# Loading the token-major copy of x in column pieces on the scalar queue, and the waits of the sum-of-squares pass that reads it

A Trainium2 kernel in raw Bass, reviewed for correctness before it was run.

## The reference

~~~python
import jax, jax.numpy as jnp
from jax import lax
import numpy as np
import math
D_MODEL = 2048
BATCH = 1
SEQ = 256
DEPTH = 1
CHUNK = 64
QUERY_BLOCK = 128
SB_HEADS = 8
SB_HEAD_DIM = 128
MLA_HEADS = 8
MLA_NOPE_DIM = 128
MLA_ROPE_DIM = 64
MLA_V_DIM = 128
MLA_Q_RANK = 768
MLA_KV_RANK = 512
N_BRANCHES = 2
D_FF = -(-8 * D_MODEL // (3 * 256)) * 256
ROPE_THETA = 10000.0
NORM_EPS = 1e-6
NEG_INF = -1e30
SB_WIDTH = SB_HEADS * SB_HEAD_DIM
MLA_QK_DIM = MLA_NOPE_DIM + MLA_ROPE_DIM
IN_WIDTHS = [SB_WIDTH, SB_WIDTH, SB_WIDTH, MLA_Q_RANK, MLA_KV_RANK, MLA_ROPE_DIM, N_BRANCHES * D_MODEL]
D_IN = int(sum(IN_WIDTHS))
IN_OFFSETS = [int(o) for o in np.cumsum(IN_WIDTHS)[:-1]]
def rms_norm(x, g):
    xf = x.astype(jnp.float32)
    y = xf * lax.rsqrt(jnp.mean(xf * xf, axis=-1, keepdims=True) + NORM_EPS)
    return (y * g.astype(jnp.float32)).astype(x.dtype)
def rope(x, positions):
    half = MLA_ROPE_DIM // 2
    inv_freq = ROPE_THETA ** (-jnp.arange(half, dtype=jnp.float32) / half)
    ang = positions.astype(jnp.float32)[..., None] * inv_freq
    if x.ndim == 4:
        ang = ang[:, :, None, :]
    cos, sin = jnp.cos(ang), jnp.sin(ang)
    xf = x.astype(jnp.float32)
    x1, x2 = xf[..., :half], xf[..., half:]
    return jnp.concatenate([x1 * cos - x2 * sin, x2 * cos + x1 * sin], axis=-1).astype(x.dtype)
def to_blocks(t):
    b, s = t.shape[:2]
    return jnp.moveaxis(t.reshape(b, s // QUERY_BLOCK, QUERY_BLOCK, *t.shape[2:]), 1, 0)
def from_blocks(t):
    t = jnp.moveaxis(t, 0, 1)
    return t.reshape(t.shape[0], -1, *t.shape[3:])
def stick_breaking_attention(q, k, v):
    seq = k.shape[1]
    scale = SB_HEAD_DIM ** -0.5
    key_pos = jnp.arange(seq)
    def one_block(args):
        qb, blk = args
        z = jnp.einsum('bqhd,bkhd->bhqk', qb, k).astype(jnp.float32) * scale
        q_pos = blk * QUERY_BLOCK + jnp.arange(QUERY_BLOCK)
        valid = key_pos[None, :] < q_pos[:, None]
        log_keep = jnp.where(valid, jax.nn.log_sigmoid(-z), 0.0)
        log_suffix = lax.cumsum(log_keep, axis=3, reverse=True) - log_keep
        w = jnp.where(valid, jnp.exp(jax.nn.log_sigmoid(z) + log_suffix), 0.0)
        return jnp.einsum('bhqk,bkhd->bqhd', w.astype(v.dtype), v)
    n_blocks = q.shape[1] // QUERY_BLOCK
    return from_blocks(lax.map(one_block, (to_blocks(q), jnp.arange(n_blocks))))
def mla_attention(q_nope, q_rope, k_nope, k_rope, v):
    seq = k_nope.shape[1]
    scale = MLA_QK_DIM ** -0.5
    key_chunk = jnp.arange(seq) // CHUNK
    def one_block(args):
        qn, qr, blk = args
        s = (jnp.einsum('bqhd,bkhd->bhqk', qn, k_nope)
             + jnp.einsum('bqhr,bkr->bhqk', qr, k_rope)).astype(jnp.float32) * scale
        q_chunk = (blk * QUERY_BLOCK + jnp.arange(QUERY_BLOCK)) // CHUNK
        allowed = key_chunk[None, :] <= q_chunk[:, None]
        p = jax.nn.softmax(jnp.where(allowed, s, NEG_INF), axis=-1)
        return jnp.einsum('bhqk,bkhd->bqhd', p.astype(v.dtype), v)
    n_blocks = q_nope.shape[1] // QUERY_BLOCK
    out = lax.map(one_block, (to_blocks(q_nope), to_blocks(q_rope), jnp.arange(n_blocks)))
    return from_blocks(out)
def first_inputs(seed: int = 0) -> dict:
    key = jax.random.key(seed)
    ks = jax.random.split(key, 20)
    f32 = jnp.float32
    def w(k, shape, fan_in):
        return jax.random.normal(k, shape, f32) * fan_in ** -0.5
    def gain(k, dim):
        return 1.0 + 0.1 * jax.random.normal(k, (DEPTH, dim), f32)
    x = jax.random.normal(ks[0], (BATCH, SEQ, D_MODEL), f32)
    offsets = jax.random.randint(ks[1], (BATCH, 1), 0, 4096) * CHUNK
    positions = (offsets + jnp.arange(SEQ, dtype=jnp.int32)[None, :]).astype(jnp.int32)
    return {
        "x": x,
        "positions": positions,
        "norm_pre_mix": gain(ks[2], D_MODEL),
        "w_in": w(ks[3], (DEPTH, D_MODEL, D_IN), D_MODEL),
        "b_gate": 0.1 * jax.random.normal(ks[4], (DEPTH, N_BRANCHES * D_MODEL), f32),
        "q_norm": gain(ks[5], MLA_Q_RANK),
        "w_uq": w(ks[6], (DEPTH, MLA_Q_RANK, MLA_HEADS * MLA_QK_DIM), MLA_Q_RANK),
        "kv_norm": gain(ks[7], MLA_KV_RANK),
        "w_ukv": w(ks[8], (DEPTH, MLA_KV_RANK, MLA_HEADS * (MLA_NOPE_DIM + MLA_V_DIM)), MLA_KV_RANK),
        "w_o_sb": w(ks[9], (DEPTH, SB_WIDTH, D_MODEL), SB_WIDTH),
        "w_o_mla": w(ks[10], (DEPTH, MLA_HEADS * MLA_V_DIM, D_MODEL), MLA_HEADS * MLA_V_DIM),
        "w_out": w(ks[11], (DEPTH, D_MODEL, D_MODEL), D_MODEL),
        "norm_post_mix": gain(ks[12], D_MODEL),
        "norm_pre_ffn": gain(ks[13], D_MODEL),
        "w_gate_up": w(ks[14], (DEPTH, D_MODEL, 2 * D_FF), D_MODEL),
        "w_down": w(ks[15], (DEPTH, D_FF, D_MODEL), D_FF),
        "norm_post_ffn": gain(ks[16], D_MODEL),
    }
def first_block(x, positions, norm_pre_mix, w_in, b_gate, q_norm, w_uq, kv_norm, w_ukv,
              w_o_sb, w_o_mla, w_out, norm_post_mix, norm_pre_ffn, w_gate_up, w_down,
              norm_post_ffn):
    b, s, _ = x.shape
    h = x
    for l in range(DEPTH):
        u = rms_norm(h, norm_pre_mix[l])
        proj = u @ w_in[l]
        q_sb, k_sb, v_sb, q_lat, kv_lat, k_r, gate_logits = jnp.split(proj, IN_OFFSETS, axis=-1)
        q_sb = q_sb.reshape(b, s, SB_HEADS, SB_HEAD_DIM)
        k_sb = k_sb.reshape(b, s, SB_HEADS, SB_HEAD_DIM)
        v_sb = v_sb.reshape(b, s, SB_HEADS, SB_HEAD_DIM)
        y_sb = stick_breaking_attention(q_sb, k_sb, v_sb).reshape(b, s, SB_WIDTH) @ w_o_sb[l]
        q = (rms_norm(q_lat, q_norm[l]) @ w_uq[l]).reshape(b, s, MLA_HEADS, MLA_QK_DIM)
        q_nope, q_rope = q[..., :MLA_NOPE_DIM], rope(q[..., MLA_NOPE_DIM:], positions)
        kv = (rms_norm(kv_lat, kv_norm[l]) @ w_ukv[l]).reshape(b, s, MLA_HEADS, MLA_NOPE_DIM + MLA_V_DIM)
        k_nope, v_mla = kv[..., :MLA_NOPE_DIM], kv[..., MLA_NOPE_DIM:]
        k_rope = rope(k_r, positions)
        y_mla = mla_attention(q_nope, q_rope, k_nope, k_rope, v_mla).reshape(b, s, MLA_HEADS * MLA_V_DIM) @ w_o_mla[l]
        gates = jax.nn.sigmoid((gate_logits + b_gate[l]).astype(jnp.float32)).astype(h.dtype)
        g_sb, g_mla = gates[..., :D_MODEL], gates[..., D_MODEL:]
        mixed = (g_sb * y_sb + g_mla * y_mla) @ w_out[l]
        h = h + rms_norm(mixed, norm_post_mix[l])
        gu = rms_norm(h, norm_pre_ffn[l]) @ w_gate_up[l]
        g, up = gu[..., :D_FF], gu[..., D_FF:]
        h = h + rms_norm((jax.nn.silu(g) * up) @ w_down[l], norm_post_ffn[l])
    return h
DEPTH_2 = 2
GRID_W = 64
N_MIXERS = 2
BLOCK_Q = 128
CHUNK_2 = 128
RMS_EPS = 1e-6
LN_EPS = 1e-5
A_HEADS = 16
A_KV_HEADS = 4
A_HEAD_DIM = D_MODEL // A_HEADS
A_GROUP = A_HEADS // A_KV_HEADS
A_WIDTH = A_HEADS * A_HEAD_DIM
A_KV_WIDTH = A_KV_HEADS * A_HEAD_DIM
A_IN = 2 * A_WIDTH + 2 * A_KV_WIDTH
R_HEADS = 8
R_QK_DIM = D_MODEL // R_HEADS
R_V_DIM = 2 * R_QK_DIM
R_QK_WIDTH = R_HEADS * R_QK_DIM
R_V_WIDTH = R_HEADS * R_V_DIM
R_IN = 2 * R_QK_WIDTH + 2 * R_V_WIDTH
R_DECAY_BASE = 5.0
N_A_LAYERS = (DEPTH_2 + 1) // N_MIXERS
N_R_LAYERS = DEPTH_2 // N_MIXERS
ALPHA = (2.0 * DEPTH_2) ** 0.25
BETA = (8.0 * DEPTH_2) ** -0.25
def axial_rope_tables(seq_len, head_dim):
    rows_n = seq_len // GRID_W
    row = jnp.repeat(jnp.arange(rows_n, dtype=jnp.float32), GRID_W)
    col = jnp.tile(jnp.arange(GRID_W, dtype=jnp.float32), rows_n)
    half = head_dim // 2
    inv_freq = ROPE_THETA ** (-jnp.arange(0, half, 2, dtype=jnp.float32) / half)
    ang_r = row[:, None] * inv_freq
    ang_c = col[:, None] * inv_freq
    ang = jnp.concatenate([ang_r, ang_r, ang_c, ang_c], axis=-1)
    return jnp.cos(ang), jnp.sin(ang)
def apply_rope(x, cos, sin):
    x32 = x.astype(jnp.float32)
    a, b, c, d = jnp.split(x32, 4, axis=-1)
    rot = jnp.concatenate([-b, a, -d, c], axis=-1)
    out = x32 * cos[None, :, None, :] + rot * sin[None, :, None, :]
    return out.astype(x.dtype)
def rms_norm_2(x, gain):
    x32 = x.astype(jnp.float32)
    y = x32 * lax.rsqrt(jnp.mean(x32 * x32, axis=-1, keepdims=True) + RMS_EPS)
    return (y * gain.astype(jnp.float32)).astype(x.dtype)
def layer_norm(x, gain, bias):
    x32 = x.astype(jnp.float32)
    mu = jnp.mean(x32, axis=-1, keepdims=True)
    var = jnp.mean(jnp.square(x32 - mu), axis=-1, keepdims=True)
    y = (x32 - mu) * lax.rsqrt(var + LN_EPS)
    return (y * gain.astype(jnp.float32) + bias.astype(jnp.float32)).astype(x.dtype)
def head_group_norm(x):
    x32 = x.astype(jnp.float32)
    mu = jnp.mean(x32, axis=-1, keepdims=True)
    var = jnp.mean(jnp.square(x32 - mu), axis=-1, keepdims=True)
    return ((x32 - mu) * lax.rsqrt(var + LN_EPS)).astype(x.dtype)
def attention_mixer(h, w_in, q_gain, k_gain, w_out, cos, sin):
    B, S, _ = h.shape
    proj = h @ w_in
    q, k, v, g = jnp.split(proj, [A_WIDTH, A_WIDTH + A_KV_WIDTH, A_WIDTH + 2 * A_KV_WIDTH], axis=-1)
    q = q.reshape(B, S, A_HEADS, A_HEAD_DIM)
    k = k.reshape(B, S, A_KV_HEADS, A_HEAD_DIM)
    v = v.reshape(B, S, A_KV_HEADS, A_HEAD_DIM)
    q = apply_rope(rms_norm_2(q, q_gain), cos, sin) * (A_HEAD_DIM ** -0.5)
    k = apply_rope(rms_norm_2(k, k_gain), cos, sin)
    n_blocks = S // BLOCK_Q
    qb_all = q.reshape(B, n_blocks, BLOCK_Q, A_KV_HEADS, A_GROUP, A_HEAD_DIM).transpose(1, 0, 3, 4, 2, 5)
    def block(qb):
        s = jnp.einsum('bkgqd,bskd->bkgqs', qb, k).astype(jnp.float32)
        p = jax.nn.softmax(s, axis=-1).astype(v.dtype)
        return jnp.einsum('bkgqs,bskd->bkgqd', p, v)
    o = lax.map(block, qb_all)
    o = o.transpose(1, 0, 4, 2, 3, 5).reshape(B, S, A_WIDTH)
    return (o * jax.nn.silu(g)) @ w_out
def chunk_retention(q, k, v, log_g, strict):
    B, S, H, dk = q.shape
    dv = v.shape[-1]
    nc = S // CHUNK_2
    def to_chunks(t):
        return t.reshape(B, nc, CHUNK_2, H, t.shape[-1]).transpose(1, 0, 3, 2, 4)
    qc, kc, vc = to_chunks(q), to_chunks(k), to_chunks(v)
    log_g = log_g.astype(jnp.float32)
    pos = jnp.arange(CHUNK_2, dtype=jnp.float32)
    diff = pos[:, None] - pos[None, :]
    mask = (diff > 0) if strict else (diff >= 0)
    intra_decay = jnp.where(mask[None], jnp.exp(log_g[:, None, None] * jnp.maximum(diff, 0.0)[None]), 0.0)
    q_decay = jnp.exp(log_g[:, None] * (pos + 1.0))[..., None]
    k_decay = jnp.exp(log_g[:, None] * (CHUNK_2 - 1.0 - pos))[..., None]
    chunk_decay = jnp.exp(log_g * CHUNK_2)[:, None, None]
    def step(state, xs):
        qb, kb, vb = xs
        q32, k32, v32 = qb.astype(jnp.float32), kb.astype(jnp.float32), vb.astype(jnp.float32)
        s = jnp.einsum('bhqd,bhkd->bhqk', q32, k32) * intra_decay
        inner = jnp.einsum('bhqk,bhkv->bhqv', s, v32)
        cross = jnp.einsum('bhqd,bhdv->bhqv', q32, state) * q_decay
        new_state = state * chunk_decay + jnp.einsum('bhkd,bhkv->bhdv', k32 * k_decay, v32)
        return new_state, (inner + cross).astype(vb.dtype)
    state0 = jnp.zeros((B, H, dk, dv), jnp.float32)
    _, out = lax.scan(step, state0, (qc, kc, vc))
    return out.transpose(1, 0, 3, 2, 4).reshape(B, S, H, dv)
def retention_mixer(h, w_in, decay_exp, w_out, cos, sin):
    B, S, _ = h.shape
    proj = h @ w_in
    q, k, v, g = jnp.split(proj, [R_QK_WIDTH, 2 * R_QK_WIDTH, 2 * R_QK_WIDTH + R_V_WIDTH], axis=-1)
    q = apply_rope(q.reshape(B, S, R_HEADS, R_QK_DIM), cos, sin)
    k = apply_rope(k.reshape(B, S, R_HEADS, R_QK_DIM), cos, sin) * (R_QK_DIM ** -0.5)
    v = v.reshape(B, S, R_HEADS, R_V_DIM)
    log_g = jnp.log1p(-jnp.exp2(-decay_exp.astype(jnp.float32)))
    fwd = chunk_retention(q, k, v, log_g[0], strict=False)
    bwd = jnp.flip(chunk_retention(jnp.flip(q, 1), jnp.flip(k, 1), jnp.flip(v, 1), log_g[1], strict=True), 1)
    o = head_group_norm(fwd + bwd).reshape(B, S, R_V_WIDTH)
    return (o * jax.nn.silu(g)) @ w_out
def second_inputs(seed: int = 0) -> dict:
    key = jax.random.key(seed)
    ks = jax.random.split(key, 12)
    f32 = jnp.float32
    x = jax.random.normal(ks[0], (BATCH, SEQ, D_MODEL), f32)
    a_col_scale = jnp.concatenate([jnp.ones((A_WIDTH + A_KV_WIDTH,), f32),
                                   jnp.full((A_KV_WIDTH,), BETA, f32),
                                   jnp.ones((A_WIDTH,), f32)])
    attn_w_in = jax.random.normal(ks[1], (N_A_LAYERS, D_MODEL, A_IN), f32) * (D_MODEL ** -0.5) * a_col_scale
    attn_q_gain = 1.0 + 0.02 * jax.random.normal(ks[2], (N_A_LAYERS, A_HEAD_DIM), f32)
    attn_k_gain = 1.0 + 0.02 * jax.random.normal(ks[3], (N_A_LAYERS, A_HEAD_DIM), f32)
    attn_w_out = jax.random.normal(ks[4], (N_A_LAYERS, A_WIDTH, D_MODEL), f32) * (A_WIDTH ** -0.5) * BETA
    r_col_scale = jnp.concatenate([jnp.ones((2 * R_QK_WIDTH,), f32),
                                   jnp.full((R_V_WIDTH,), BETA, f32),
                                   jnp.ones((R_V_WIDTH,), f32)])
    ret_w_in = jax.random.normal(ks[5], (N_R_LAYERS, D_MODEL, R_IN), f32) * (D_MODEL ** -0.5) * r_col_scale
    base = R_DECAY_BASE + jnp.arange(R_HEADS, dtype=f32)
    base2 = jnp.stack([base, base[::-1]], axis=0)
    ret_decay_exp = base2[None] + 0.1 * jax.random.normal(ks[6], (N_R_LAYERS, 2, R_HEADS), f32)
    ret_w_out = jax.random.normal(ks[7], (N_R_LAYERS, R_V_WIDTH, D_MODEL), f32) * (R_V_WIDTH ** -0.5) * BETA
    ln_gain = 1.0 + 0.02 * jax.random.normal(ks[8], (DEPTH_2, D_MODEL), f32)
    ln_bias = 0.02 * jax.random.normal(ks[9], (DEPTH_2, D_MODEL), f32)
    return {"x": x, "attn_w_in": attn_w_in, "attn_q_gain": attn_q_gain, "attn_k_gain": attn_k_gain,
            "attn_w_out": attn_w_out, "ret_w_in": ret_w_in, "ret_decay_exp": ret_decay_exp,
            "ret_w_out": ret_w_out, "ln_gain": ln_gain, "ln_bias": ln_bias}
def second_block(x, attn_w_in, attn_q_gain, attn_k_gain, attn_w_out, ret_w_in, ret_decay_exp,
              ret_w_out, ln_gain, ln_bias):
    S = x.shape[1]
    cos_a, sin_a = axial_rope_tables(S, A_HEAD_DIM)
    cos_r, sin_r = axial_rope_tables(S, R_QK_DIM)
    for i in range(DEPTH_2):
        j = i // N_MIXERS
        if i % N_MIXERS == 0:
            y = attention_mixer(x, attn_w_in[j], attn_q_gain[j], attn_k_gain[j], attn_w_out[j], cos_a, sin_a)
        else:
            y = retention_mixer(x, ret_w_in[j], ret_decay_exp[j], ret_w_out[j], cos_r, sin_r)
        x = layer_norm(ALPHA * x + y, ln_gain[i], ln_bias[i])
    return x
def setup_inputs(seed=0):
    out = dict(first_inputs(seed))
    for name, value in second_inputs(seed + 1).items():
        if name != "x":
            out[name + "_2"] = value
    return out
def reference(
    x, positions, norm_pre_mix, w_in, b_gate, q_norm, w_uq, kv_norm, w_ukv, w_o_sb, w_o_mla,
    w_out, norm_post_mix, norm_pre_ffn, w_gate_up, w_down, norm_post_ffn, attn_w_in_2,
    attn_q_gain_2, attn_k_gain_2, attn_w_out_2, ret_w_in_2, ret_decay_exp_2, ret_w_out_2,
    ln_gain_2, ln_bias_2,
):
    x = first_block(
        x, positions, norm_pre_mix, w_in, b_gate, q_norm, w_uq, kv_norm, w_ukv, w_o_sb, w_o_mla,
        w_out, norm_post_mix, norm_pre_ffn, w_gate_up, w_down, norm_post_ffn,
    )
    return second_block(
        x, attn_w_in_2, attn_q_gain_2, attn_k_gain_2, attn_w_out_2, ret_w_in_2, ret_decay_exp_2,
        ret_w_out_2, ln_gain_2, ln_bias_2,
    )
_drawn_inputs = setup_inputs
def setup_inputs(seed=0):
    import zlib
    import numpy as np
    out = dict(_drawn_inputs(seed))
    spreads = {}
    factors = {'q_norm': 2.935, 'attn_q_gain_2': 8.0, 'attn_k_gain_2': 8.0}
    for name, (base, spread) in spreads.items():
        noise = np.random.default_rng([zlib.crc32(name.encode()), seed]).standard_normal(out[name].shape)
        drawn = base * np.exp(spread * noise) if base else spread * noise
        out[name] = __import__('jax').numpy.asarray(drawn.astype(out[name].dtype))
    for name, factor in factors.items():
        out[name] = (out[name] * factor).astype(out[name].dtype)
    return out
~~~

## The kernel before

This version passed the check below.

Parts that the change does not touch are left out, as marked.

~~~python
from collections import namedtuple
from contextlib import ExitStack
import numpy as np
import concourse.bass as bass
from concourse import mybir
F32, F32R, I32 = mybir.dt.float32, mybir.dt.float32r, mybir.dt.int32
ALU = mybir.AluOpType
ACT = mybir.ActivationFunctionType
AX = mybir.AxisListType
ds = bass.ds
P = 128
T = 2
TOK = T * P
D = 2048
DK = D // P
SB_H, HD = 8, 128
MLA_H, ROPE, QK_DIM = 8, 64, 192
Q_RANK, KV_RANK = 768, 512
D_FF = 5632
A_H, A_KV = 16, 4
R_H, R_QK, R_V = 8, 256, 512
EPS, LN_EPS = 1e-6, 1e-5
ALPHA = (2.0 * 2) ** 0.25
BIG = -1e30
RSQRT_SEED = float(0x5F3759DF)
ROUND = 12582912.0
PI_F = 3.1415925
R = 4
UE = 1024
CW = 512
UNITS = {}
# ... lines 32 to 37 left out
N_UNITS = _n
TILES = {"ffn": 0, "a": 8, "r": 16}
BANKED = {"out": 0, "down": 7, "aout": 14, "rout": 21}
DVE_STAGE = {name: i + 1 for i, name in enumerate(('r1', 'ang', 'krot_done', 'rlat', 'mla_end', 'r2', 'attn_end', 'ret_end'))}
ACT_STAGE = {name: i + 1 for i, name in enumerate(('ss_x', 'sines', 'ss_lat', 'kr_hi', 'lg'))}
# ... lines 43 to 89 left out
def build(nc, x, xT, positions, g_pre, w_in, b_gate, g_lat, w_uq, w_ukv, w_o_sb, w_o_mla, w_out, g_post_mix,
# ... lines 91 to 93 left out
    gates_dram = nc.dram_tensor("gates_scratch", (TOK, 2 * D), F32, kind="Internal").ap()
    with ExitStack() as ctx:
# ... lines 96 to 148 left out
        K = 1024
# ... lines 150 to 161 left out
        lat = place("lat", [P, T, 1344], F32, h0 + 74 * K)
        x_tok = place("x_tok", [P, T, D], F32, h0 + 54 * K)
        xT_raw = place("xT_raw", [P, DK, TOK], F32, h0 + 70 * K)
        W = h0 + 86 * K
# ... lines 166 to 230 left out
        acc = ctx.enter_context(nc.psum_tensor("acc", [P, 2, T, CW], F32))
        aux = ctx.enter_context(nc.psum_tensor("aux", [P, 4, CW], F32))
# ... lines 233 to 235 left out
        def sem(name):
            if name not in names:
                names[name] = ctx.enter_context(nc.semaphore(name))
# ... lines 239 to 270 left out
        def _(sp):
# ... lines 272 to 330 left out
            def ret(i):
                cols = [i * CW, i * CW + 2048, i * 1024 + 4096, i * 1024 + 4608, i * 1024 + 8192, i * 1024 + 8704]
                for c, col in enumerate(cols):
                    chunk(UNITS["ret"] + 8 * c, i, 48, r_w_in, 8, col)
            repeat(sp, 4, ret)
            rows("rout", 32, r_w_out)
            for n in range(4 * T):
                t, cols = n // 4, slice(n % 4 * CW, (n % 4 + 1) * CW)
                sp.wait_ge(sem("result"), n + 1)
                sp.dma_start(out[t * P:(t + 1) * P, cols], h[:, t, cols]).then_inc(sem("stored"), 16)
            sp.wait_ge(sem("stored"), 16 * 4 * T)
        @block.gpsimd
# ... lines 343 to 371 left out
        def _(pe):
# ... lines 373 to 376 left out
            def unit(base, i, per, pair, kt0, restart=None, sh=xh, sl=xl, width=CW):
                slot, turn, r, n = unit_of(base, i, per)
                pe.wait_ge(lo_done, r + 1)
                for k in range(2):
                    for t in range(T):
                        tok = slice(t * P, (t + 1) * P)
                        last = three(acc[:, pair, t, 0:width], sh[:, kt0 + k, tok], sl[:, kt0 + k, tok],
                                     whi[:, slot, k * width:(k + 1) * width], wlo[:, slot, k * width:(k + 1) * width],
# ... lines 385 to 401 left out
            def rows(name, n_kt, sh, sl, free, turned, copied, meanwhile=None):
                def by_tile():
                    for t in range(T):
                        tok = slice(t * P, (t + 1) * P)
                        for half in range(2):
                            if t == 0:
# ... lines 408 to 410 left out
                            for c in range(2):
                                cols = slice(c * CW, (c + 1) * CW)
                                for k in range(2):
                                    slot, turn, r, n = unit_of(UNITS[name] + 2 * k + half, 0, 4)
# ... lines 415 to 417 left out
                                    last = three(banks[4 * t + 2 * half + c], sh[:, k, tok], sl[:, k, tok],
                                                 whi[:, slot, cols], wlo[:, slot, cols], start=k == 0, stop=False)
                                    if t == 1 and c == 1 and k == 0:
                                        last.then_inc(used, half + 1)
# ... lines 422 to 425 left out
                def body(i):
                    for k in range(4):
                        pe.wait_ge(sem(name + "_stage"), i * 4 + k + 3)
                        for half in range(2):
                            slot, turn, r, n = unit_of(UNITS[name] + 4 + 2 * k + half, i, 8)
                            pe.wait_ge(lo_done, r + 1)
                            for c in range(2):
                                for t in range(T):
                                    tok = slice(t * P, (t + 1) * P)
                                    cols = slice(c * CW, (c + 1) * CW)
                                    buf = (k + 2) % 4
                                    last = three(banks[4 * t + 2 * half + c], sh[:, buf, tok], sl[:, buf, tok],
                                                 whi[:, slot, cols], wlo[:, slot, cols], start=False, stop=False)
                            last.then_inc(used, 1)
                def half_body():
                    for k in range(2):
                        kt = n_kt - 6 + k
                        pe.wait_ge(sem(name + "_stage"), kt + 1)
                        for half in range(2):
                            slot, turn, r, n = unit_of(UNITS[name] + 2 * kt + half, 0, 4)
                            pe.wait_ge(lo_done, r + 1)
                            for c in range(2):
                                for t in range(T):
                                    tok = slice(t * P, (t + 1) * P)
                                    cols = slice(c * CW, (c + 1) * CW)
                                    last = three(banks[4 * t + 2 * half + c], sh[:, kt % 4, tok], sl[:, kt % 4, tok],
                                                 whi[:, slot, cols], wlo[:, slot, cols], start=False, stop=False)
                            last.then_inc(used, 1)
                def deep():
                    for t in range(T):
                        tok = slice(t * P, (t + 1) * P)
                        for half in range(2):
                            for c in range(2):
                                cols = slice(c * CW, (c + 1) * CW)
                                for kt in range(n_kt - 4, n_kt):
                                    slot, turn, r, n = unit_of(UNITS[name] + 2 * kt + half, 0, 4)
# ... lines 462 to 468 left out
                                    last = three(banks[4 * t + 2 * half + c], sh[:, kt % 4, tok], sl[:, kt % 4, tok],
                                                 hi[:, cols], lo[:, cols], start=False, stop=False)
                                if (t, half, c) == (1, 1, 1):
                                    last.then_inc(used, 2 * R)
# ... lines 473 to 488 left out
            def first_unit():
                for k in range(2):
                    pe.wait_ge(sem("x_split"), k + 1)
                    pe.wait_ge(lo_done if k else first_lo, 1)
                    for t in range(T):
                        tok = slice(t * P, (t + 1) * P)
                        last = three(acc[:, 1, t], xh[:, k, tok], xl[:, k, tok], whi[:, 0, k * CW:(k + 1) * CW],
                                     wlo[:, 0, k * CW:(k + 1) * CW], start=k == 0, stop=False)
# ... lines 497 to 581 left out
            for c in range(4):
# ... lines 583 to 588 left out
                for u in range(2):
                    slot, turn, r, n = unit_of(UNITS["ukv"] + 2 * c + u, 0, 4)
                    pe.wait_ge(lo_done, r + 1)
                    for k in range(2):
                        for t in range(T):
                            tok = slice(t * P, (t + 1) * P)
                            last = three(acc[:, c % 2, t], latTh[:, 6 + 2 * u + k, tok], latTl[:, 6 + 2 * u + k, tok],
                                         whi[:, slot, k * CW:(k + 1) * CW], wlo[:, slot, k * CW:(k + 1) * CW],
# ... lines 597 to 651 left out
            def mla_logits(n, hh):
# ... lines 653 to 656 left out
                for t in range(T):
                    tok, keys = slice(t * P, (t + 1) * P), slice(0, (t + 1) * P)
                    cols = slice(t * TOK, t * TOK + (t + 1) * P)
                    three(s[:, cols], mqh[:, hh, 0, tok], mql[:, hh, 0, tok], mqh[:, hh, 2, keys], mql[:, hh, 2, keys],
                          False, False)
                    last = three(s[:, cols], mqh[:, hh, 1, tok], mql[:, hh, 1, tok], krh[:, keys], krl[:, keys],
                                 False, False)
                last.then_inc(sem("mla_s"), 1)
# ... lines 665 to 672 left out
            def mla_values(n, hh):
# ... lines 674 to 677 left out
                for kt in range(T):
                    rows_ = slice(kt * P, (kt + 1) * P)
                    last = three(aux[:, 2, kt * P:TOK], mqh[:, hh, 3, rows_], mql[:, hh, 3, rows_],
                                 mph[:, kt, kt * P:TOK], mpl[:, kt, kt * P:TOK], kt == 0, False)
# ... lines 682 to 718 left out
            def first_units(name, phase, done, split_at=(1, 2, 5, 6), turn_late=()):
                for t in range(T):
                    if t == 1:
                        for b in turn_late:
                            turn_block(0, b, done, name)
                        for b in range(4):
                            turn_block(1, b, done, name)
                    tok = slice(t * P, (t + 1) * P)
                    for u in range(4):
                        n = UNITS[phase] + u
# ... lines 729 to 778 left out
            def ag_logits(n, e, kv):
                pe.wait_ge(sem("ag_q"), n + 1)
                at_least(pe, sem("ag_exp"), n - 1)
                for t in range(T):
                    tok = slice(t * P, (t + 1) * P)
                    last = three(aux[:, e % 2, t * TOK:(t + 1) * TOK], aqh[:, e % 2, tok], aql[:, e % 2, tok],
                                 kvh[:, kv, 0], kvl[:, kv, 0], True, False)
# ... lines 786 to 794 left out
            def ag_values(n, kv):
                pe.wait_ge(sem("ag_pl"), n + 1)
                at_least(pe, sem("ag_o"), n)
                for kt in range(T):
                    keys = slice(kt * P, (kt + 1) * P)
                    last = three(aux[:, 3, 0:TOK], kvh[:, kv, 1, keys], kvl[:, kv, 1, keys], aph[:, kt], apl[:, kt],
                                 kt == 0, False)
# ... lines 802 to 832 left out
                        else:
                            ag_ptr(g * 4 + u // 2, u // 2)
                        if u == 5 and not first:
                            ag_turn(g - 1, acc[:, 1 - c])
            repeat(pe, 2, ag)
            def ag_free(half):
                if half == 0:
                    pe.wait_ge(sem("ag_cpD"), 3)
                else:
                    pe.wait_ge(sem("ag_silu"), 4)
                    ag_values(15, 1)
            def ag_turned():
                pe.wait_ge(sem("ag_pl"), 16)
                pe.wait_ge(sem("ag_o"), 16)
                ag_turn(3, aux[:, 2:4])
            rows("aout", DK, osh3, osl3, ag_free, ag_turned, lambda: pe.wait_ge(sem("ag_cpD"), 4),
                 lambda bank: turn_after(bank, {2: (0, 1)}, "attn_done", "r"))
            first_units("r", "ret", "attn_done", (1, 2, 3, 4), (2, 3))
            def r_turn(n):
                pe.wait_ge(sem("r_rot"), n + 1)
                at_least(pe, sem("r_qlo"), 2 * n)
                turn_blocks(s1, 4).then_inc(sem("r_ctr"), 1)
            def r_scores(n, hh):
                pe.wait_ge(sem("r_qlo"), n)
                for jt in range(T):
                    keys = slice(jt * P, (jt + 1) * P)
                    for kt in range(2):
                        last = three(aux[:, 2 + hh, jt * TOK:(jt + 1) * TOK], rqh[:, 1, 2 * hh + kt, keys],
                                     rql[:, 1, 2 * hh + kt, keys], rqh[:, 0, 2 * hh + kt], rql[:, 0, 2 * hh + kt],
                                     kt == 0, False)
                last.then_inc(sem("r_s"), 1)
            def r_out(i, hh):
                pe.wait_ge(sem("r_pl"), i * 2 + hh + 1)
                pe.wait_ge(sem("r_evD"), i * 6 + hh + 3)
                for t in range(T):
                    tok = slice(t * P, (t + 1) * P)
                    for jt in range(T):
                        last = three(aux[:, 2 * hh + t], pth[:, hh, jt, tok], ptl[:, hh, jt, tok],
                                     rvh[:, hh, jt], rvl[:, hh, jt], jt == 0, False)
                last.then_inc(sem("r_o"), 1)
            def r_gturn(i, hh, bank0=0):
                pe.wait_ge(sem("r_evD"), i * 6 + hh + 5)
                turn_blocks(s0, 4, bank0).then_inc(sem("r_gtr"), 1)
            def ret(i):
                first = isinstance(i, int) and i == 0
                for c in range(6):
                    at_least(pe, sem("r_evA"), i * 6 + c - 1)
                    at_least(pe, sem("r_evD"), i * 6 + c - 1)
                    for u in range(4 if first and c == 0 else 0, 8):
                        if first and c == 0 and u in (4, 6):
                            pe.wait_ge(sem("tile_lo"), TILES["r"] + u + 2)
                        unit(UNITS["ret"] + 8 * c + u, i, 48, c % 2, 2 * u)
                        if c == 0 and u == 3 and not first:
                            r_gturn(i - 1, 1)
                        if c == 1 and u == 4:
                            at_least(pe, sem("r_gcpA"), i * 2)
                            at_least(pe, sem("r_gcpD"), i * 2)
                            r_turn(i * 2)
                        if c == 2 and u == 4:
                            r_turn(i * 2 + 1)
                        if c == 3 and u in (0, 1):
                            r_scores(i * 4 + 4, u)
                        if c == 4 and u == 2:
                            r_out(i, 0)
                        if c == 4 and u == 5:
                            pe.wait_ge(sem("r_pl"), i * 2 + 2)
                            r_out(i, 1)
                        if c == 5 and u == 4:
                            pe.wait_ge(sem("r_norm"), i * 2 + 1)
                            r_gturn(i, 0)
            repeat(pe, 4, ret)
            def r_free(half):
                pe.wait_ge(sem("r_evA"), 23 + half)
            def r_turned():
                pe.wait_ge(sem("r_gcpA"), 7)
                pe.wait_ge(sem("r_gcpD"), 7)
                pe.wait_ge(sem("r_norm"), 8)
                r_gturn(3, 1, 2)
            def r_copied():
                pe.wait_ge(sem("r_gcpA"), 8)
                pe.wait_ge(sem("r_gcpD"), 8)
            rows("rout", 32, osh4, osl4, r_free, r_turned, r_copied)
        @block.scalar
        def _(act):
            own = Own(act, act_own)
            A = nc.scalar.activation
            def split(base, i, per):
                slot, turn, r, n = unit_of(base + R, i, per)
                if isinstance(n, int) and n >= N_UNITS:
                    return
                if is_apart(n):
                    act.wait_ge(apart[n].landed, apart[n].landings)
                    A(apart[n].hi, apart[n].raw, ACT.Copy).then_inc(apart_hi, 1)
                    return
                act.wait_ge(landed[slot], 16 * (turn + 1))
                at_least(act, used, used_first(n))
                A(whi[:, slot], raw[:, slot], ACT.Copy).then_inc(hi_done, 1)
            def stage(name, src, sh, kt0, i=0):
                kt = i * 4 + kt0
                if kt0 >= 4:
                    act.wait_ge(used, i * 8 + UNITS[name] + 2 * kt0 - 6)
                else:
                    act.wait_ge(used, UNITS[name] - 8)
                A(sh[:, kt0 % 4], src[:, kt] if isinstance(kt, int) else src[:, ds(kt, 1)].squeeze(1),
                      ACT.Copy).then_inc(sem(name + "_sthi"), 1)
            def rows(name, n_kt, src, sh, turned):
                base = UNITS[name]
                turned()
                for u in range(4):
                    split(base + u, 0, 4)
                for kt in (4, 5):
                    stage(name, src, sh, kt)
                def body(i):
                    for k in range(4):
                        for half in range(2):
                            split(base + 4 + 2 * k + half, i, 8)
                        stage(name, src, sh, 6 + k, i)
                repeat(act, (n_kt - 8) // 4, body)
                last = base + 2 * n_kt - 3 * R
                for u in (0, 1, 4, 2):
                    split(last + u, 0, R)
                stage(name, src, sh, n_kt - 2)
                for u in (5, 3, 6):
                    split(last + u, 0, R)
                stage(name, src, sh, n_kt - 1)
                split(last + 7, 0, R)
            act.dma_start(gpre_c[:], g_pre).then_inc(sem("gain_in"), 16)
            act.dma_start(xT_raw[:, 0:2], xT[:, 0:2]).then_inc(sem("x_in0"), 16)
            act.wait_ge(dve_own, 2)
            A(warm[:, 1:2], warm[:, 0:1], ACT.Copy)
            act.wait_ge(sem("gain_in"), 16)
            def x_hi(k):
                if k in pieces:
                    act.wait_ge(sem(f"x_in{pieces.index(k)}"), 16)
                A(xh[:, k], xT_raw[:, k], ACT.Copy, scale=gpre_c[:, k:k + 1]).then_inc(sem("x_hi"), 1)
            x_hi(0)
            act.wait_ge(landed[0], 16)
            A(whi[:, 0, 0:CW], raw[:, 0, 0:CW], ACT.Copy).then_inc(first_hi, 1)
            x_hi(1)
            A(whi[:, 0, CW:UE], raw[:, 0, CW:UE], ACT.Copy).then_inc(hi_done, 1)
            for u in range(1, R):
                x_hi(2 * u)
                x_hi(2 * u + 1)
                split(u - R, 0, R)
            def x_squares():
                act.wait_ge(sem("x_tok_in"), 16)
                for t in range(T):
                    own.step(A(whole[1], x_tok[:, t], ACT.Square, accum_out=ssum[:, t:t + 1]))
                act.wait_ge(consts, 80)
                A(ident_r[:], ident[:], ACT.Copy).then_inc(sem("act_stage"), 1)
            def ev(name, c, pair, base, dst, scale, src=None):
                act.wait_ge(used, base)
                A(dst, acc[:, pair, 0] if src is None else src, ACT.Copy, scale=scale).then_inc(sem(name), 1)
            def cp(name, dst, src, c):
                act.wait_ge(sem(name + "_tr"), c + 1)
                A(dst, src, ACT.Copy).then_inc(sem(name + "_cpA"), 1)
            def flat(x_):
                return x_.rearrange("p a b -> p (a b)")
            def qkv(i):
                for c in range(2):
                    for u in range(8):
                        if c == 0 and u < 4 and isinstance(i, int) and i == 0:
                            x_hi(2 * (R + u))
                            x_hi(2 * (R + u) + 1)
                        split(UNITS["qk"] + 8 * c + u, i, 16)
                        first = isinstance(i, int) and i == 0
                        if u == 4 and not first:
                            cp("qkv", flat(qkT[:, ds(i * 8 + c * 4 - 4, 2)]), aux[:, 0], i * 2 + c - 1)
                        if c == 0 and u == 2 and first:
                            act.dma_start(x_tok[:], x.rearrange("(t p) n -> p t n", p=P)).then_inc(sem("x_tok_in"), 16)
                        if c == 1 and u == 1 and first:
                            x_squares()
                        if c == 1 and u == 3 and first:
                            act.wait_ge(sem("dve_stage"), DVE_STAGE["r1"])
                            ev("qkv_evA", 0, 1, UNITS["qk"] + 8, s0[:, 0], r1[:, 0:1])
                        if c == 1 and u == 5 and first:
                            cp("qkv", flat(qkT[:, 0:2]), aux[:, 0], 0)
                    if c == 1 or not first:
                        ev("qkv_evA", 0, 1 - c, i * 16 + 8 * (c + 1) + UNITS["qk"], s0[:, 0], r1[:, 0:1])
            repeat(act, 2, qkv)
            act.wait_ge(sem("masks"), 64)
            A(ntri[:], mask_raw[:, 0:P], ACT.Copy)
            A(nones[:], mask_raw[:, P:2 * P], ACT.Copy)
            A(mask_sb[:], mask_raw[:, 2 * P:5 * P], ACT.Copy)
            own.step(A(mask_mla[:], mask_raw[:, 5 * P:9 * P], ACT.Copy))
            act.wait_ge(sem("dve_stage"), DVE_STAGE["ang"])
            own.step(A(kk[:], ang[:], ACT.Sin))
            A(ang[:], angc[:], ACT.Sin).then_inc(sem("act_stage"), 1)
            for c in range(3):
                for u in range(8):
                    split(UNITS["lat"] + 8 * c + u, 0, 8)
                    if u == 4 and c == 0:
                        cp("qkv", flat(qkT[:, 12:14]), aux[:, 0], 3)
                ev("qkv_evA", 0, 0, UNITS["lat"] + 8 * (c + 1), lat[:, 0, c * 448:(c + 1) * 448], r1[:, 0:1],
                   acc[:, 1 - c % 2, 0, 0:448])
            def lat_hi(blocks):
                for b in blocks:
                    act.wait_ge(sem("lat_tr"), b // 2 + 1)
                    A(latTh[:, b], aux[:, b // 2 % 4, (b % 2) * TOK:(b % 2 + 1) * TOK], ACT.Copy,
                      scale=glat_c[:, b:b + 1]).then_inc(sem("lat_hi"), 1)
            def lat_squares():
                act.wait_ge(sem("qkv_evA"), 7)
                act.wait_ge(sem("qkv_evD"), 7)
                for t in range(T):
                    own.step(A(s0[:, 0], lat[:, t, 0:CW], ACT.Square, accum_out=ssum[:, t:t + 1]))
                    own.step(A(s0[:, 0, 0:256], lat[:, t, CW:Q_RANK], ACT.Square, accum_out=ssum[:, 2 + t:3 + t]))
                    own.step(A(s0[:, 0], lat[:, t, Q_RANK:Q_RANK + KV_RANK], ACT.Square, accum_out=ssum[:, 4 + t:5 + t]))
                A(s0[:, 0, 0:1], s0[:, 0, 0:1], ACT.Copy).then_inc(sem("act_stage"), 1)
            for c in range(2):
                for u in range(8):
                    split(UNITS["v"] + 8 * c + u, 0, 8)
                    if c == 0 and u == 3:
                        lat_hi(range(8))
                    if c == 0 and u == 5:
                        lat_squares()
                    if c == 0 and u == 7:
                        lat_hi(range(8, 10))
                        act.wait_ge(sem("kr_tr"), 1)
                        A(krh[:], aux[:, 1, 0:TOK], ACT.Copy).then_inc(sem("act_stage"), 1)
                ev("qkv_evA", 0, c, UNITS["v"] + 8 * (c + 1), v_sb[:, 0, c * CW:(c + 1) * CW], r1[:, 0:1])
            act.wait_ge(sem("dve_stage"), DVE_STAGE["rlat"])
            for c in range(4):
                for u in range(3):
                    split(UNITS["uq"] + 3 * c + u, 0, 4)
                    if u == 2 and c:
                        cp("uq", flat(qnT[:, 2 * c - 2:2 * c]), aux[:, 0], c - 1)
                ev("uq_evA", 0, 0, UNITS["uq"] + 3 * (c + 1), s0[:, 0, 0:384], rlat[:, 0:1], acc[:, c % 2, 0, 0:384])
            for c in range(4):
                for u in range(2):
                    split(UNITS["ukv"] + 2 * c + u, 0, 4)
                    if u == 1 and c == 0:
                        cp("uq", flat(qnT[:, 6:8]), aux[:, 0], 3)
                    if u == 1 and c:
                        cp("ukv", flat(knT[:, 2 * c - 2:2 * c]), aux[:, 2], c - 1)
                act.wait_ge(used, UNITS["ukv"] + 2 * (c + 1))
                src = acc[:, c % 2, 0].rearrange("p (h v d) -> p h v d", h=2, v=2)
                A(s0[:, 0, 0:256].rearrange("p (h d) -> p h d", h=2), src[:, :, 0], ACT.Copy, scale=rlat[:, 2:3])
                A(vm[:, 0, 2 * c:2 * c + 2], src[:, :, 1], ACT.Copy, scale=rlat[:, 2:3]).then_inc(sem("ukv_evA"), 1)
            act.wait_ge(sem("ukv_evA"), 4)
            def at(t_, n):
                return t_[:, n] if isinstance(n, int) else t_[:, ds(n, 1)].squeeze(1)
            def two(t_, n):
                return t_[:, n:n + 2] if isinstance(n, int) else t_[:, ds(n, 2)]
            def sb_stage(n):
                at_least(act, sem("sb_v"), n)
                A(sth[:, :, 0], two(qkT, n * 2), ACT.Copy, scale=HD ** -0.5)
                A(sth[:, :, 1], two(qkT, n * 2 + 8), ACT.Copy)
                for t in range(T):
                    last = A(sth[:, :, 2, t * P:(t + 1) * P],
                             v_sb[:, t, ds(n * 2 * HD, 2 * HD)].rearrange("p (h d) -> p h d", h=2), ACT.Copy)
                last.then_inc(sem("sb_sthi"), 1)
            def sb_softplus(n):
                act.wait_ge(sem("sb_z"), n + 1)
                own.step(A(sbt[:], aux[:, 0:2, 0:384], ACT.Abs))
                own.step(A(sbt[:], sbt[:], ACT.Exp, scale=-1.0))
                A(sbt[:], sbt[:], ACT.Ln, bias=1.0).then_inc(sem("sb_ln"), 1)
            def sb_rounded(n):
                act.wait_ge(sem("sb_L"), n + 1)
                A(sbh[:], sbt[:], ACT.Copy).then_inc(sem("sb_hi"), 1)
            def sb_weights(n):
                act.wait_ge(sem("sb_s"), n + 1)
                own.step(A(sbt[:], aux[:, 0:2, 0:384], ACT.Exp))
                A(sbh[:], sbt[:], ACT.Copy).then_inc(sem("sb_w"), 1)
            def sb_out(n):
                act.wait_ge(sem("sb_v"), n + 1)
                A(two(yTh, n * 2), aux[:, 2:4, 0:TOK], ACT.Copy).then_inc(sem("sb_yh"), 1)
            def gate_bias(i):
                act.dma_start(bias_t[:], b_gate[ds(i * CW, CW)].partition_broadcast(P)).then_inc(sem("bias_in"), 16)
            def sigmoid(i):
                act.wait_ge(sem("gate_dve"), i + 1)
                A(s0[:], s0[:], ACT.Sigmoid).then_inc(sem("gate_act"), 1)
                act.wait_ge(sem("gate_act"), i + 1)
                act.dma_start(gates_dram[:, ds(i * CW, CW)].rearrange("(t p) n -> p t n", p=P),
                              s0[:]).then_inc(sem("gate_out"), 16)
            def gates_sb(i):
                for c in range(2):
                    n = i * 2 + c
                    first = isinstance(n, int) and n == 0
                    if not first:
                        sb_out(n - 1)
                    sb_stage(n)
                    for u in range(8):
                        split(UNITS["gate"] + 8 * c + u, i, 16)
                        if u == 1:
                            if first:
                                cp("ukv", flat(knT[:, 6:8]), aux[:, 2], 3)
                            sb_softplus(n)
                        if u == 3:
                            sb_rounded(n)
                        if u == 5:
                            sb_weights(n)
                        if u == 6 and not first:
                            sigmoid(n - 1)
                        if u == 6:
                            gate_bias(n)
            repeat(act, 2, gates_sb, own)
            sb_out(3)
            act.wait_ge(sem("sb_y"), 4)
            def mla_stage(n, hh, i):
                at_least(act, sem("mla_v"), n - 1)
                A(mqh[:, hh, 0], at(qnT, n), ACT.Copy)
                half = slice(hh * ROPE, (hh + 1) * ROPE)
                A(mqh[half, hh, 1], at(qrT[half], i), ACT.Copy)
                A(mqh[:, hh, 2], at(knT, n), ACT.Copy)
                A(mqh[:, hh, 3].rearrange("p (t d) -> p t d", t=T), vm[:, :, ds(n, 1)].squeeze(2) if not isinstance(n, int) else vm[:, :, n],
                  ACT.Copy).then_inc(sem("mla_sthi"), 1)
            def mla_exp(n):
                act.wait_ge(sem("mla_max"), n + 1)
                for t in range(T):
                    last = A(mp[:, t], aux[:, 0, t * TOK:(t + 1) * TOK], ACT.Exp, bias=nmax[:, 0, t:t + 1],
                             accum_out=psum_[:, 0, t:t + 1])
                last.then_inc(sem("mla_exp"), 1)
            def mla_ph(n):
                act.wait_ge(sem("mla_tr"), n + 1)
                at_least(act, sem("mla_v"), n)
# ... lines 1148 to 1422 left out
        def _(dve):
            own = Own(dve, dve_own)
            V = nc.vector
# ... lines 1426 to 1559 left out
            for half in range(2):
                cols = slice(half * 32, half * 32 + 32)
                own.mark(V.tensor_copy(cos_m[:, :, cols], ang[:]))
                own.mark(V.tensor_scalar(sin_m[:, :, cols], kk[:], -1.0 if half == 0 else 1.0, None, ALU.mult))
            own.wait()
            for c in range(3):
# ... lines 1566 to 1638 left out
            def sb_stage(n):
# ... lines 1640 to 1642 left out
                for t in range(T):
                    tok = slice(t * P, (t + 1) * P)
                    last = V.tensor_tensor(stl[:, :, 2, tok],
                                           v_sb[:, t, ds(n * 2 * HD, 2 * HD)].rearrange("p (h d) -> p h d", h=2),
# ... lines 1647 to 1686 left out
            for hh in range(2):
                other = slice((1 - hh) * ROPE, (2 - hh) * ROPE)
                V.memset(f32(mqh[other, hh, 1]), 0.0)
                V.memset(f32(mql[other, hh, 1]), 0.0)
            def mla_stage(n, hh, i):
                dve.wait_ge(sem("mla_sthi"), n + 1)
                V.tensor_tensor(mql[:, hh, 0], at(qnT, n), f32(mqh[:, hh, 0]), ALU.subtract)
                half = slice(hh * ROPE, (hh + 1) * ROPE)
                V.tensor_tensor(mql[half, hh, 1], at(qrT[half], i), f32(mqh[half, hh, 1]), ALU.subtract)
                V.tensor_tensor(mql[:, hh, 2], at(knT, n), f32(mqh[:, hh, 2]), ALU.subtract)
# ... lines 1697 to 1773 left out
            def lo_of_tile(name, t, b, gain=None):
                dve.wait_ge(sem("tile_hi"), TILES[name] + 4 * t + b + 1)
                src, tok = banks[4 * t + b], slice(t * P, (t + 1) * P)
                if gain is None:
                    last = V.tensor_tensor(xl[:, 4 * b:4 * b + 4, tok], src.rearrange("p (k n) -> p k n", k=4),
# ... lines 1779 to 1785 left out
            def add_normed(n_before, name, phase, gain_row, tmp, done, gain=None):
                def cols(x_, b):
                    return x_[:, b * CW:(b + 1) * CW]
                def gained(t, b):
                    dve.wait_ge(sem("ss_banks"), n_before + 4 * t + b + 1)
                    if t == 1:
                        dve.wait_ge(sem(done), b + 1)
                    own.mark(V.tensor_tensor(cols(tmp, b), banks[4 * t + b], cols(gain_row, b), ALU.mult))
                def added(t):
                    own.step(V.tensor_reduce(rs_t[:, 8 + t:9 + t], ssum[:, 4 * t:4 * t + 4], AX.X, ALU.add))
                    own.step(V.tensor_scalar(rs_v[:, t:t + 1], rs_t[:, 8 + t:9 + t], 1.0 / D, EPS, ALU.mult, ALU.add))
                    rsqrt_one(t, lambda b: None)
                    for b in range(4):
                        V.scalar_tensor_tensor(cols(h[:, t], b), cols(tmp, b), rs_y[:, t:t + 1], cols(h[:, t], b),
                                               ALU.mult, ALU.add).then_inc(sem(done), 1)
                for b in range(4):
# ... lines 1802 to 1995 left out
            def add_layer_norm(product, end, tab, done, name=None):
                def cols(x_, b):
                    return x_[:, b * CW:(b + 1) * CW]
                def added(t, b):
                    bank_ready(product, end, 4 * t + b)
                    own.mark(V.scalar_tensor_tensor(cols(h[:, t], b), cols(h[:, t], b), float(ALPHA), banks[4 * t + b],
                                                    ALU.mult, ALU.add))
                    return own.now()
                for t in range(T):
                    for b in range(4):
# ... lines 2006 to 2008 left out
                        dve.wait_ge(dve_own, ready)
                        own.mark(V.bn_stats(stats[:, t, b], cols(h[:, t], b)))
                        if t == 1 and b < 2 and name:
                            lo_of_tile(name, 0, b)
# ... lines 2013 to 2015 left out
                    rsqrt_one(t, lambda b: own.mark(V.scalar_tensor_tensor(
                        cols(h[:, t], b), cols(h[:, t], b), mv[:, t, 0:1], cols(tab[:, 0], b), ALU.subtract, ALU.mult)))
                    for b in range(4):
                        V.scalar_tensor_tensor(cols(h[:, t], b), cols(h[:, t], b), rs_y[:, t:t + 1], cols(tab[:, 1], b),
                                               ALU.mult, ALU.add).then_inc(sem(done), 1)
                if name:
# ... lines 2022 to 2131 left out
def constants():
# ... lines 2133 to 2143 left out
    def axial(dim):
        row = np.repeat(np.arange(TOK // 64, dtype=f), 64)
        col = np.tile(np.arange(64, dtype=f), TOK // 64)
# ... lines 2147 to 2161 left out
def kernel(**inputs):
# ... lines 2163 to 2182 left out
    args = {k: nc.dram_tensor(k, v.shape, mybir.dt.from_np(v.dtype), kind="ExternalInput").ap() for k, v in arrays.items()}
    args["out"] = nc.dram_tensor("out", (TOK, D), F32, kind="ExternalOutput").ap()
# ... lines 2185 to 2188 left out
~~~

## The change

The single 2 MiB load of `x_tok` from the scalar queue is cut into eight [128, 512] pieces, one issued after each weight split of the first q/k units. The large transfer then no longer sits in one burst between the weight chunks that feed TensorE. The sum-of-squares pass waits per token tile, so tile 0 can be squared once its four pieces are in and tile 1 once all eight are.

~~~diff
--- before.py
+++ after.py
@@ -974,10 +974,10 @@
                 x_hi(2 * u)
                 x_hi(2 * u + 1)
                 split(u - R, 0, R)
             def x_squares():
-                act.wait_ge(sem("x_tok_in"), 16)
                 for t in range(T):
+                    act.wait_ge(sem("x_tok_in"), 64 * (t + 1))
                     own.step(A(whole[1], x_tok[:, t], ACT.Square, accum_out=ssum[:, t:t + 1]))
                 act.wait_ge(consts, 80)
                 A(ident_r[:], ident[:], ACT.Copy).then_inc(sem("act_stage"), 1)
             def ev(name, c, pair, base, dst, scale, src=None):
@@ -987,8 +987,11 @@
                 act.wait_ge(sem(name + "_tr"), c + 1)
                 A(dst, src, ACT.Copy).then_inc(sem(name + "_cpA"), 1)
             def flat(x_):
                 return x_.rearrange("p a b -> p (a b)")
+            def bring_tokens(n):
+                t, cols = n // 4, slice(n % 4 * CW, (n % 4 + 1) * CW)
+                act.dma_start(x_tok[:, t, cols], x[t * P:(t + 1) * P, cols]).then_inc(sem("x_tok_in"), 16)
             def qkv(i):
                 for c in range(2):
                     for u in range(8):
                         if c == 0 and u < 4 and isinstance(i, int) and i == 0:
@@ -997,10 +1000,10 @@
                         split(UNITS["qk"] + 8 * c + u, i, 16)
                         first = isinstance(i, int) and i == 0
                         if u == 4 and not first:
                             cp("qkv", flat(qkT[:, ds(i * 8 + c * 4 - 4, 2)]), aux[:, 0], i * 2 + c - 1)
-                        if c == 0 and u == 2 and first:
-                            act.dma_start(x_tok[:], x.rearrange("(t p) n -> p t n", p=P)).then_inc(sem("x_tok_in"), 16)
+                        if first and 0 < 8 * c + u < 9:
+                            bring_tokens(8 * c + u - 1)
                         if c == 1 and u == 1 and first:
                             x_squares()
                         if c == 1 and u == 3 and first:
                             act.wait_ge(sem("dve_stage"), DVE_STAGE["r1"])
~~~

## The check

The check is the build for the chip, then a run in the instruction-level simulator with its race detector on. The run must end, and the outputs must be finite and agree with the reference within bounds. The ways it can end:

A. it passes
B. a data race: two accesses to the same memory (SBUF, PSUM or DRAM) that nothing orders, a PSUM bank conflict among them
C. a semaphore race: a wait that different increments can meet, or an increment or clear that is not ordered with a wait and can change what the wait sees
D. deadlock or hang: instructions wait on each other for ever, whether the build finds the cycle, the simulator stops, or the run times out
E. NaN or inf turns up in an output or on the way
F. wrong values: finite, but they differ from the reference by more than the check allows
G. a read of memory that was never written or still holds another tile's data, or an access out of bounds
H. the build refuses the kernel: no space, an operand or instruction that the hardware rules do not allow, or a check of the builder such as low-precision accumulation
I. the chip stops the program with an error

## The review, before the run

**Piece count and indices.** `bring_tokens` runs when `first and 0 < 8 * c + u < 9`, so n takes 0 to 7 once each. That is u=1..7 with c=0, then c=1, u=0. With `t, cols = n // 4, slice(n % 4 * CW, ...)`, pieces 0–3 cover tile 0 and pieces 4–7 cover tile 1, each 4 × 512 = 2048 columns. The source `x[t * P:(t + 1) * P, cols]` and the destination `x_tok[:, t, cols]` are both [128, 512] F32. Layout matches the old `(t p) n -> p t n` load. `first` is assigned before its use. Safe.

**Totals and liveness.** Eight DMAs of 16 give 128, and the last wait is 64 × 2 = 128. `x_squares` runs at c=1, u=1, after piece 7 was issued at c=1, u=0. No wait exceeds what is issued before it, so these waits add no deadlock.

**The wait for tile 0.** `act.wait_ge(sem("x_tok_in"), 64 * (t + 1))` waits for 64 at t=0. By then all eight pieces have been issued, and nothing on the scalar engine has waited for an earlier piece. All eight add to the same semaphore, so 64 may be reached by increments other than those of pieces 0–3.

The Trainium skill's DMA page says completion is not FIFO per issuing engine. It says a DMA's engines finish independently, and asks for one semaphore per in-flight slot. With 128 partitions, each piece posts sixteen separate +1s. Pieces 0, 1, 2 and 4 give 64 with piece 3 missing. Partial counts mix too: 15 from each of pieces 0–3 plus 4 from piece 4 is also 64.

The ACTIVATE `A(whole[1], x_tok[:, t], ACT.Square, accum_out=...)` could then read columns still in flight. The splits between issues wait on `landed` and `used`, which concern weight slots. They do not order piece 3 before piece 4.

The t=1 wait of 128 is sound: it is the full total and only all eight can meet it. The fault is confined to t=0.

**Comparison with neighbouring code.** Other DMA semaphores shown are waited for at a full total or have one transfer per count. Examples are `sem("masks"), 64`, `consts, 80`, the final `16 * 4 * T` on `stored`, separate `x_in{...}` semaphores per piece, and `landed[slot]` per slot. `gate_bias(n)` follows `sigmoid(n - 1)`, which waits on DVE. The old load was one DMA with one wait of 16. The partial wait on a shared count is the odd one out.

**Buffer reuse.** `x_tok` spans h0+54K to h0+70K, and `xT_raw` starts at h0+70K, so the two do not overlap. The first piece is issued one unit earlier than the old load and the rest at u=2 or later. No shown write falls in that range that early. The left-out placements cannot be checked, but the shift is small.

**Other readers.** Another wait on `x_tok_in` at the old value 16 could lie in left-out code. None is shown, and the square pass is the only visible reader.

**Numerics and build rules.** If the data is in place, values are unchanged: the same ACTIVATE runs over the same 2048 elements per tile. The DMAs are plain F32 copies with contiguous 2 KiB rows, so nothing is cast, transposed or placed in PSUM.

**Least trusted place.** It is the wait of 64 at t=0. A detector that checks which increments can satisfy a wait should refuse it as a semaphore race. If it looked only at memory it would name `x_tok`. If it took one queue's DMAs as ordered, the version would pass.

Chances: A 14%, B 10%, C 70%, D 1%, E 1%, F 1%, G 2%, H 1%, I 0%.

Forecast: C

## The result

The version failed with a semaphore race.

~~~text
SemaphoreRace: Activation (I-10343) waits for semaphore $219 x_tok_in >= 64, which can be met by Activation (I-10305) (incremented it to 16), Activation (I-10312) (incremented it to 32), Activation (I-10318) (incremented it to 48), Activation (I-10322) (incremented it to 64) and also by Activation (I-10326) (incremented it to 80), Activation (I-10330) (incremented it to 96), Activation (I-10334) (incremented it to 112), Activation (I-10338) (incremented it to 128): on hardware the wait may pass after either.
~~~

## The repair

A later version passed the same check. Against the failing version:

~~~diff
--- before.py
+++ after.py
@@ -969,20 +969,20 @@
             act.wait_ge(landed[0], 16)
             A(whi[:, 0, 0:CW], raw[:, 0, 0:CW], ACT.Copy).then_inc(first_hi, 1)
             x_hi(1)
             A(whi[:, 0, CW:UE], raw[:, 0, CW:UE], ACT.Copy).then_inc(hi_done, 1)
             for u in range(1, R):
                 x_hi(2 * u)
                 x_hi(2 * u + 1)
                 split(u - R, 0, R)
             def x_squares():
+                act.wait_ge(sem("x_tok_in"), 16 * 8)
                 for t in range(T):
-                    act.wait_ge(sem("x_tok_in"), 64 * (t + 1))
                     own.step(A(whole[1], x_tok[:, t], ACT.Square, accum_out=ssum[:, t:t + 1]))
                 act.wait_ge(consts, 80)
                 A(ident_r[:], ident[:], ACT.Copy).then_inc(sem("act_stage"), 1)
             def ev(name, c, pair, base, dst, scale, src=None):
                 act.wait_ge(used, base)
                 A(dst, acc[:, pair, 0] if src is None else src, ACT.Copy, scale=scale).then_inc(sem(name), 1)
             def cp(name, dst, src, c):
                 act.wait_ge(sem(name + "_tr"), c + 1)
                 A(dst, src, ACT.Copy).then_inc(sem(name + "_cpA"), 1)
~~~

## Why

**The fault.** The change turns one load into eight, all counting on one semaphore. `bring_tokens(n)` issues `act.dma_start(x_tok[:, t, cols], ...)` with `.then_inc(sem("x_tok_in"), 16)`. The guard `if first and 0 < 8 * c + u < 9:` lets n run from 0 to 7. Pieces 0–3 fill token tile 0 and pieces 4–7 fill token tile 1. `x_squares` then waits for a running total, `act.wait_ge(sem("x_tok_in"), 64 * (t + 1))`, which is 64 for t=0 and 128 for t=1.

**How the message comes about.** `x_squares()` is called at c=1, u=1. In program order the eight issues at c=0, u=1..7 and c=1, u=0 all come before it. Nothing shown on the scalar engine waits on `x_tok_in` between those issues. When the wait for 64 is reached, eight increments of 16 may therefore all be outstanding.

The tool names eight increments by Activation, at running values 16, 32, 48, 64 and then 80, 96, 112, 128. Counted in issue order, the first four are pieces 0–3. They reach 64 and are the ones the wait intends. The other four are pieces 4–7, listed after "and also by". Four whole completions out of the eight reach 64, and pieces 0, 1, 2 and 4 are such a set. Sixty-four says that some four transfers' worth of increments arrived, not that tile 0 is complete. The message names only the wait for 64. The wait for 128 equals the whole total, so no increment can stand in for another.

The weight splits between the issues do not close the gap. They wait on `landed` and `used`, or on `apart[n].landed`, which concern weights, and not on an earlier piece of `x_tok`.

**The repair.** The removed line is the wait inside the loop. The line that cures the fault is `act.wait_ge(sem("x_tok_in"), 16 * 8)`, placed before the loop. Its value, 128, is the sum of all eight increments, so it passes only when every piece has landed. No threshold on `x_tok_in` below its total remains in `x_squares`.

This is a cure and not a silenced check, because both squares now read `x_tok` only after all its bytes are in. It gives up the early start on tile 0. The new wait is the old wait's place with a value that matches eight transfers instead of one. `bring_tokens` and its guard are untouched by the repair, so cutting the load into pieces was not itself the fault.

A second way, not run, keeps the early start: give each token tile its own semaphore and wait for 64 on each. Each wait would then equal the whole total of its semaphore.

**Not settled.** The run reports a possible ordering. It does not show that a stale column was read or that `ssum` came out wrong. It also does not show how the pieces' completion times fall around the squares.

## On a chip

It can do harm on a chip: the skill's DMA page says completion is not in order per issuing engine, and reports stale reads on trn2 when two DMAs in flight shared a semaphore. Here the tile 0 square could take columns that have not landed and leave a wrong sum in `ssum[:, 0:1]`, with no error raised by this wait. How often that would happen with this spacing of issues was not measured.

## The review in hindsight

The forecast was right. The deciding step was to ask which increments could satisfy the wait for 64, after establishing that "all eight pieces have been issued, and nothing on the scalar engine has waited for an earlier piece". The counterexample "Pieces 0, 1, 2 and 4 give 64 with piece 3 missing" is the ambiguity the tool reports, and the review also ruled out the splits as an ordering between pieces. It separated the sound wait of 128 from the faulty 64, which matches both the message and the repair. It kept some weight on a data race and on a pass if one queue's DMAs counted as ordered; the run decided for the semaphore.

## What to carry to other kernels

When one DMA is cut into several on one semaphore, compare every wait with the total that can be issued before it. A wait below that total does not by itself say which transfers landed, even when all come from one queue in order. Either wait for the full total, as the version that passed does, or give each transfer in flight its own semaphore, as the skill page asks, or each group its own, and wait for that semaphore's full total.
